# A change to a kernel

A Trainium2 kernel in raw Bass. Each change is traced through the code before it is run; then its result is given, and at the end why.

## The inputs

From the reference program:

~~~python
D_MODEL = 1024
BATCH = 1
SEQ = 128
DEPTH = 2
DEC_BATCH = 1
DEC_SEQ = 256
PAST_LEN = 128
GRID_W = 64
Q_BLOCK = 128
ROPE_THETA = 10000.0
RMS_EPS = 1e-6
LN_EPS = 1e-5
CONV_CH = D_MODEL // 2
CONV_WIDTH = 31
CONV_PAD = CONV_WIDTH // 2
HEAD_DIM = 64
GQA_HEADS = (D_MODEL // 2) // HEAD_DIM
GQA_KV_HEADS = 2
GQA_GROUP = GQA_HEADS // GQA_KV_HEADS
EVEN_SPLITS = [2 * CONV_CH, 2 * CONV_CH + GQA_HEADS * HEAD_DIM, 2 * CONV_CH + (GQA_HEADS + GQA_KV_HEADS) * HEAD_DIM]
EVEN_IN = 2 * CONV_CH + (GQA_HEADS + 2 * GQA_KV_HEADS) * HEAD_DIM
EVEN_OUT = CONV_CH + GQA_HEADS * HEAD_DIM
DIFF_HD = 64
DIFF_HEADS = (D_MODEL // 2) // (2 * DIFF_HD)
DIFF_W = DIFF_HEADS * 2 * DIFF_HD
LAMBDA_INIT = 0.8 - 0.6 * math.exp(-0.3 * 1)
MLA_HEADS = 8
MLA_NOPE = 64
MLA_ROPE = 32
MLA_QK = MLA_NOPE + MLA_ROPE
MLA_V = 64
MLA_Q_RANK = 256
MLA_KV_RANK = 128
ODD_SPLITS = [DIFF_W, 2 * DIFF_W, 3 * DIFF_W, 3 * DIFF_W + MLA_Q_RANK, 3 * DIFF_W + MLA_Q_RANK + MLA_KV_RANK]
~~~

The reference program's inputs, by name, type and shape:

~~~text
x_prompt: float32 [1, 128, 1024]
x_sample: float32 [1, 256, 1024]
cache_l0_gqa_k: float32 [1, 128, 2, 64]
cache_l0_gqa_v: float32 [1, 128, 2, 64]
cache_l1_diff_k: float32 [1, 128, 4, 2, 64]
cache_l1_diff_v: float32 [1, 128, 4, 128]
cache_l1_mla_ckv: float32 [1, 128, 128]
cache_l1_mla_krope: float32 [1, 128, 32]
c: float32 [1, 1024]
c_ctx: float32 [1024]
l0_ada_w: float32 [1024, 6144]
l0_ada_b: float32 [6144]
l0_norm1_g: float32 [1024]
l0_norm2_g: float32 [1024]
l0_w_in: float32 [1024, 1792]
l0_conv_dw_w: float32 [31, 512]
l0_conv_dw_b: float32 [512]
l0_conv_ln_g: float32 [512]
l0_conv_ln_b: float32 [512]
l0_q_norm_g: float32 [64]
l0_k_norm_g: float32 [64]
l0_w_out: float32 [1024, 1024]
l0_ffn_w1: float32 [1024, 2816]
l0_ffn_w3: float32 [1024, 2816]
l0_ffn_w2: float32 [2816, 1024]
l1_ada_w: float32 [1024, 6144]
l1_ada_b: float32 [6144]
l1_norm1_g: float32 [1024]
l1_norm2_g: float32 [1024]
l1_w_in: float32 [1024, 1952]
l1_diff_q_norm_g: float32 [64]
l1_diff_k_norm_g: float32 [64]
l1_lambda_q1: float32 [64]
l1_lambda_k1: float32 [64]
l1_lambda_q2: float32 [64]
l1_lambda_k2: float32 [64]
l1_diff_subln_g: float32 [128]
l1_mla_q_a_norm_g: float32 [256]
l1_mla_w_qb: float32 [256, 768]
l1_mla_kv_a_norm_g: float32 [128]
l1_mla_w_kvb: float32 [128, 1024]
l1_mla_q_norm_g: float32 [96]
l1_mla_k_norm_g: float32 [96]
l1_w_out: float32 [1024, 1024]
l1_router_w: float32 [1024, 8]
l1_moe_w1: float32 [8, 1024, 1408]
l1_moe_w3: float32 [8, 1024, 1408]
l1_moe_w2: float32 [8, 1408, 1024]
~~~

## The kernel

This version passes the check below. Parts that the changes do not touch are left out, as marked.

~~~python
import math
from contextlib import ExitStack
import numpy as np
import concourse.bass as bass
from concourse import mybir
F32 = mybir.dt.float32
F32R = mybir.dt.float32r
U32 = mybir.dt.uint32
ACT = mybir.ActivationFunctionType
ALU = mybir.AluOpType
AX = mybir.AxisListType
P = 128
D = 1024
KD = D // P
NT = 3
TOK = NT * P
NC = 512
CT = NC // P
CW = 31
PAD = CW // 2
CSEG = [(PAD, 0, P), (3 * PAD + P, P, 2 * P)]
CLEN = 4 * PAD + TOK
COUT = CLEN - 2 * PAD
HD = 64
DIFF_W = 512
MLA_H, NOPE, ROPE, VD, QR, KVR = 8, 64, 32, 64, 256, 128
QK = NOPE + ROPE
LAMBDA_INIT = 0.8 - 0.6 * math.exp(-0.3 * 1)
NE = 8
FE = 1408
FT = FE // P
FC = 4
FN = FE // FC
YC = 4
YN = D // YC
RMS_EPS = 1e-6
LN_EPS = 1e-5
R = 2
S = 2
SLOT = KD * FN
assert SLOT == FT * YN
AHEAD = S - 1
C_ID, C_LN = 0, 128
C_COS, C_SIN = 256, 384
C_COSR, C_SINR = 512, 576
C_SEL, C_SELB = 640, 642
C_IOTA, C_EPS = 898, 906
C_END = 908
def constants():
# ... lines 50 to 54 left out
    col = np.tile(np.arange(64), n // 64).astype(np.float32)
# ... lines 56 to 66 left out
    c[[0, 1, 4], C_SELB:C_SELB + P] = 1.0
    c[[2, 3, 4], C_SELB + P:C_SELB + 2 * P] = 1.0
    c[:, C_IOTA:C_IOTA + NE] = np.arange(NE)
    c[:, C_EPS] = RMS_EPS
    c[:, C_EPS + 1] = LN_EPS
    return c
def trunk_step(nc, A, out):
    ctx = ExitStack()
    with ctx:
        def sb(name, shape, dt=F32):
            return ctx.enter_context(nc.sbuf_tensor(name, shape, dt))
        def sem(name):
            return ctx.enter_context(nc.semaphore(name))
        x = sb("x", [P, NT, D])
        hTh = sb("hTh", [P, KD, TOK], F32R)
        hTl = sb("hTl", [P, KD, TOK], F32R)
        work = sb("work", [P, NT * FE])
        raw = sb("raw", [P, R, SLOT])
        Wh = sb("Wh", [P, S, SLOT], F32R)
        Wl = sb("Wl", [P, S, SLOT], F32R)
        gate_b = sb("gate_b", [P, 2, 2, D])
        cst = sb("cst", [P, C_END])
        hf = sb("hf", [P, 2, TOK])
        scr = sb("scr", [P, 1024])
        csil = sb("csil", [P, 2 * KD])
        chl = sb("chl", [P, KD, P], F32R)
# ... lines 93 to 97 left out
        comb = sb("comb", [P, NT, NE])
        comb_e = sb("comb_e", [P, NT])
        mx8 = sb("mx8", [P, NT, 8])
        ix8 = sb("ix8", [P, NT, 8], U32)
        ix8f = sb("ix8f", [P, NT, 8])
        rt = sb("rt", [P, 64])
        marks = sb("marks", [P, 64])
        cckv = sb("cckv", [P, KVR])
        ckr = sb("ckr", [P, ROPE])
        def phase(*specs):
            with ExitStack() as own:
                return [own.enter_context(nc.sbuf_tensor(n, s, d)) for n, s, d in specs]
        stage, stage_w = phase(("stage", [P, P], F32), ("stage_w", [P, P], F32))
# ... lines 111 to 113 left out
            ("qT0", [P, 4, TOK], F32), ("kT0", [P, 4 * P], F32), ("PT0", [P, 2, TOK], F32),
            ("ck0", [P, P], F32), ("cv0", [P, P], F32))
        gTh, gTl = phase(("gTh", [P, FT, TOK], F32R), ("gTl", [P, FT, TOK], F32R))
        zd, qT1, kT1, PT1, cdk, cdv = phase(
            ("zd", [P, NT, 3 * DIFF_W], F32), ("qT1", [P, 4, TOK], F32), ("kT1", [P, 4, 4 * P], F32),
            ("PT1", [P, 2, TOK], F32), ("cdk", [P, DIFF_W], F32), ("cdv", [P, DIFF_W], F32))
        kv, kT2, qT2, PT2 = phase(
            ("kv", [P, 4, 1024], F32), ("kT2", [P, 8, 4 * P], F32), ("qT2", [P, 8, TOK], F32),
            ("PT2", [P, 2, TOK], F32))
        xn = work[:, 0:NT * D].rearrange("p (t n) -> p t n", t=NT)
        gt = work[:, :].rearrange("p (t n) -> p t n", t=NT)
        zm = work[:, 0:NT * 416].rearrange("p (t n) -> p t n", t=NT)
        ktmp = work[:, 1248:2784].rearrange("p (b n) -> p b n", b=2)
        osb = work[:, 1248:1760]
        od = work[:, 1760:2016]
# ... lines 129 to 132 left out
        ident = cst[:, C_ID:C_ID + P]
# ... lines 134 to 136 left out
        G = {}
        at = 0
# ... lines 139 to 145 left out
        V_N = {(0, 0): 16, (0, 1): 24, (1, 0): 32, (1, 1): 40}
        V_DWB, V_LNG, V_LNB = 48, 52, 56
        psA = [ctx.enter_context(nc.psum_tensor(f"psA{i}", [P, 512], F32)) for i in range(3)]
        psB = [ctx.enter_context(nc.psum_tensor(f"psB{i}", [P, 512], F32)) for i in range(3)]
        psT = [ctx.enter_context(nc.psum_tensor(f"psT{i}", [P, 512], F32)) for i in range(2)]
# ... lines 151 to 153 left out
        def unit(kt, n, *pieces):
            units.append((pieces, kt, n))
        base = {}
        for l in range(2):
# ... lines 158 to 180 left out
            for j in range(YC):
                unit(KD, YN, (0, w_out[:, :, j * YN:(j + 1) * YN]))
            if l == 1:
                base["router"] = len(units)
                unit(KD, NE, (0, rows(A["l1_router_w"])))
            base["ffn", l] = len(units)
            for i in range(2 if l == 0 else NE):
                for j in range(3 * FC):
                    unit(KD if j < 2 * FC else FT, FN if j < 2 * FC else YN, (0, None))
        n_units = len(units)
        ffn_w = [
            (A["l0_ffn_w1"].rearrange("(k p) (e n) -> e p k n", p=P, e=2),
             A["l0_ffn_w3"].rearrange("(k p) (e n) -> e p k n", p=P, e=2),
# ... lines 194 to 198 left out
        landed, count = [], [0] * R
        for u, (pieces, _, _) in enumerate(units):
            count[u % R] += 16 * len(pieces)
            landed.append(count[u % R])
        def raw_of(u):
            _, kt, n = units[u]
            return raw[:, u % R, 0:kt * n]
        def hi_of(u):
            _, kt, n = units[u]
            return Wh[:, u % S, 0:kt * n]
        def lo_of(u):
            _, kt, n = units[u]
            return Wl[:, u % S, 0:kt * n]
        def by_k(view, u):
            return view.rearrange("p (k n) -> p k n", k=units[u][1])
        first = {}
        groups = {"A": 0, "B": 0, "T": 0}
        def takes(name, a=0, b=0, t=0):
            first[name] = dict(groups)
            groups["A"] += a
            groups["B"] += b
            groups["T"] += t
        takes("setup", t=2)
        for l in range(2):
# ... lines 223 to 236 left out
                takes("prep2", t=14)
                takes("attend2", a=24, b=3, t=24 + NT)
            takes(("out", l), b=NT * YC)
            takes(("norm", l, 1), t=KD)
            if l == 1:
                takes("router", b=NT)
            k = 2 if l == 0 else NE
            takes(("ffn", l), a=12 * k, b=24 * k, t=FT * k)
        raw_landed = [sem(f"raw_landed{i}") for i in range(R)]
        hi_ready = sem("hi_ready")
        lo_ready = sem("lo_ready")
        psA_full, psA_free = sem("psA_full"), sem("psA_free")
        psB_full, psB_free = sem("psB_full"), sem("psB_free")
        psT_full, psT_free = sem("psT_full"), sem("psT_free")
# ... lines 251 to 273 left out
        x_added = sem("x_added")
# ... lines 275 to 277 left out
        comb_ready = sem("comb_ready")
        logit_e = sem("logit_e")
        router_in = sem("router_in")
        lam_in = sem("lam_in")
        lam_e = sem("lam_e")
        gT_hi = sem("gT_hi")
        conv_chain = sem("conv_chain")
        def wait(eng, s, v):
            if not isinstance(v, int) or v > 0:
                eng.wait_ge(s, v)
        H, at = {}, 0
        for name, n in (("norm0", KD), ("att0", NT), ("conv", CT), ("norm1", KD), ("norm2", KD),
                        ("att1", NT), ("latT", 3), ("att2", NT), ("norm3", KD)):
            H[name] = at
            at += n
        last_group = {}
        for l in range(2):
            for u in range(24):
                last_group[base["ada", l] + u] = ("B", first["ada", l]["B"] + u)
            for j in range(YC):
                last_group[base["out", l] + j] = ("B", first["out", l]["B"] + NT * j + NT - 1)
            f = first["ffn", l]
            for i in range(2 if l == 0 else NE):
                for j in range(3 * FC):
                    if j < 2 * FC and j % 2 == 0:
                        g = ("A", f["A"] + 12 * i + NT * (j // 2) + NT - 1)
                    elif j < 2 * FC:
                        g = ("B", f["B"] + 24 * i + NT * (j // 2) + NT - 1)
                    else:
# ... lines 307 to 319 left out
        TGROUPS = {2: (0, 1), 4: (2, 3, 4), 6: (5, 6, 7), 8: (8, 9, 10)}
# ... lines 321 to 323 left out
            return first[f"attend{a}"]["T"] + s + sum(otile_at(t) <= s for t in range(NT - 1))
        def otgroup(a, t):
            f = first[f"attend{a}"]["T"]
            return f + otile_at(t) + t if t < NT - 1 else f + 8 * NT + NT - 1
        def ckvT(h):
            return h[:, 6:8, :].rearrange("p a b -> p (a b)")[:, 0:4 * P]
        def yv(c):
            return cpad[:, c, 0:TOK]
        qm = work[:, 1248:3552].rearrange("p (t n) -> p t n", t=NT)
        SS, RT, RC = 96, 112, 128
        def keys_of(t):
            return [0] if t == 0 else [1, 2, 3]
        def key_cols(t):
            return (0, P) if t == 0 else (P, 4 * P)
        def head0(s):
# ... lines 339 to 356 left out
        ATT = [
# ... lines 358 to 361 left out
        NS = 8 * NT
# ... lines 363 to 369 left out
        def _(sp):
            def load(u, i=0, j=0, view=None):
                _, kt, n = units[u + j]
                wait(sp, lo_ready, u + j + 12 * i - R + 1)
                dst = by_k(raw_of(u + j), u + j)
                if view is not None:
                    sp.dma_start(dst, view).then_inc(raw_landed[(u + j) % R], 16)
                    return
                pieces = units[u + j][0]
                for c, src in pieces:
                    sp.dma_start(dst[:, :, c:c + n // len(pieces)], src).then_inc(raw_landed[(u + j) % R], 16)
            def load_ffn(l, i):
                w1, w3, w2 = ffn_w[l]
                for j in range(3 * FC):
                    if j < 2 * FC:
                        c = j // 2
                        view = (w1, w3)[j % 2][i, :, :, c * FN:(c + 1) * FN]
                    else:
                        c = j - 2 * FC
                        view = w2[i, :, :, c * YN:(c + 1) * YN]
                    load(base["ffn", l], i, j, view)
            sp.dma_start(stage[0:KD, :], A["c_ctx"].rearrange("(k p) -> k p", p=P)).then_inc(const_in, 16)
            sp.dma_start(stage[KD:2 * KD, :], A["c"].rearrange("b (k p) -> (b k) p", p=P)).then_inc(const_in, 16)
            sp.dma_start(cst[:, :], A["consts"]).then_inc(const_in, 16)
            for (l, w), r in V_N.items():
                sp.dma_start(stage[r:r + KD, :],
                             A[f"l{l}_norm{w + 1}_g"].rearrange("(k p) -> k p", p=P)).then_inc(const_in, 16)
            for name, r in (("l0_conv_dw_b", V_DWB), ("l0_conv_ln_g", V_LNG), ("l0_conv_ln_b", V_LNB)):
                sp.dma_start(stage[r:r + CT, :], A[name].rearrange("(k p) -> k p", p=P)).then_inc(const_in, 16)
            sp.dma_start(stage_w[0:CW * CT, :],
                         A["l0_conv_dw_w"].rearrange("w (k p) -> (w k) p", p=P)).then_inc(const_in, 16)
            for l in range(2):
                for u in range(base["ada", l], base["ffn", l]):
                    load(u)
                with sp.Fori(0, 2 if l == 0 else NE) as i:
                    load_ffn(l, i)
            sp.wait_ge(x_added, 12 * (2 + 2 + NE))
            sp.dma_start(out[0][0], x[:, 0, :]).then_inc(y_out, 16)
            sp.dma_start(out[1][0].rearrange("(t p) n -> p t n", p=P), x[:, 1:NT, :]).then_inc(y_out, 16)
            sp.wait_ge(y_out, 32)
            sp.wait_ge(state_out, 16 * 6)
        @block.gpsimd
        def _(pool):
            pool.dma_start(x[:, 0, :], A["x_prompt"][0]).then_inc(x_in, 16)
            pool.dma_start(x[:, 1:NT, :], A["x_sample"][0].rearrange("(t p) n -> p t n", p=P)).then_inc(x_in, 16)
            for name, view in G.items():
                pool.dma_start(view, A[name].partition_broadcast(P)).then_inc(gains_in, 16)
            pool.dma_start(cckv[:, :], A["cache_l1_mla_ckv"][0]).then_inc(cache_in, 16)
            pool.dma_start(ckr[:, :], A["cache_l1_mla_krope"][0]).then_inc(cache_in, 16)
            def bias_row(l):
                wait(pool, psB_free, first["ada", l]["B"])
                pool.wait_ge(psT_full, first["ada", l]["T"])
                pool.dma_start(mrow[4:5, :], A[f"l{l}_ada_b"].rearrange("(a n) -> a n", a=1)).then_inc(bias_in, 16)
            def mods_done(l):
                pool.wait_ge(psB_free, first["mods", l]["B"] + 8)
                pool.wait_ge(psT_free, first["mods", l]["T"] + 1)
            def add(b, i=0):
                for j in range(YC):
                    for t in range(NT):
                        pool.wait_ge(psB_free, b + j * NT + t + 1 + 24 * i)
                        dst = x[:, t, j * YN:(j + 1) * YN]
                        pool.tensor_tensor(dst, dst, ytmp[:, t, :], ALU.add).then_inc(x_added, 1)
            bias_row(0)
            mods_done(0)
            pool.dma_start(ck0[:, :], A["cache_l0_gqa_k"].rearrange("b s h d -> (b s) (h d)")).then_inc(cache_in, 16)
            pool.dma_start(cv0[:, :], A["cache_l0_gqa_v"].rearrange("b s h d -> (b s) (h d)")).then_inc(cache_in, 16)
            pool.memset(cpad[:, :, :], 0.0).then_inc(pool_chain, 1)
            pool.wait_ge(z_ready, 1)
            pool.dma_start(out[2].rearrange("b s h d -> (b s) (h d)"), zq[:, 0, 512:640]).then_inc(state_out, 16)
            pool.dma_start(out[3].rearrange("b s h d -> (b s) (h d)"), zq[:, 0, 640:768]).then_inc(state_out, 16)
            add(first["out", 0]["B"])
            with pool.Fori(0, 2) as i:
                add(first["ffn", 0]["B"] + 12, i)
            bias_row(1)
            mods_done(1)
            pool.dma_start(cdk[:, :], A["cache_l1_diff_k"].rearrange("b s h j d -> (b s) (h j d)")).then_inc(cache_in, 16)
            pool.dma_start(cdv[:, :], A["cache_l1_diff_v"].rearrange("b s h d -> (b s) (h d)")).then_inc(cache_in, 16)
            pool.wait_ge(state_out, 32)
            pool.wait_ge(z_ready, 4)
            pool.dma_start(out[4].rearrange("b s h j d -> (b s) (h j d)"), zd[:, 0, 512:1024]).then_inc(state_out, 16)
            pool.dma_start(out[5].rearrange("b s h d -> (b s) (h d)"), zd[:, 0, 1024:1536]).then_inc(state_out, 16)
            pool.wait_ge(state_out, 64)
            pool.wait_ge(z_ready, 7)
            pool.dma_start(out[6][0], zm[:, 0, QR:QR + KVR]).then_inc(state_out, 16)
            pool.dma_start(out[7][0], zm[:, 0, QR + KVR:416]).then_inc(state_out, 16)
            add(first["out", 1]["B"])
            with pool.Fori(0, NE) as i:
                add(first["ffn", 1]["B"] + 12, i)
        @block.scalar
        def _(act):
            chain = [0]
            def link(ins):
                chain[0] += 1
                ins.then_inc(act_chain, 1)
                act.wait_ge(act_chain, chain[0])
            def split_hi(u, i=0, per=12):
# ... lines 466 to 470 left out
                elif not isinstance(i, int):
                    act.wait_ge(psB_full, last_group[u - S + per][1] + 1 + per * (i - 1))
                act.copy(hi_of(u), raw_of(u)).then_inc(hi_ready, 1)
            def step(u):
                if u + AHEAD < n_units:
# ... lines 476 to 526 left out
            def ffn(l):
                u0, f, k = base["ffn", l], first["ffn", l], (2 if l == 0 else NE)
                act.wait_ge(state_out, 32)
                with act.Fori(0, k) as i:
                    for j in range(3 * FC):
                        if j + AHEAD < 3 * FC:
                            split_hi(u0 + j + AHEAD, i)
                        elif l == 0:
                            split_hi(u0 + j + AHEAD, i)
                        else:
                            with act.If(i < k - 1):
                                split_hi(u0 + j + AHEAD, i)
                        if j < 2 * FC and j % 2 == 0:
                            for t in range(NT):
                                g = f["A"] + NT * (j // 2) + t
                                act.wait_ge(psA_full, g + 1 + 12 * i)
                                act.activation(gt[:, t, j // 2 * FN:(j // 2 + 1) * FN], psA[g % 3][:, 0:FN],
                                               ACT.Silu).then_inc(psA_free, 1)
                        for q in TGROUPS.get(j, ()):
                            act.wait_ge(psT_full, f["T"] + q + 1 + FT * i)
                            act.copy(gTh[:, q, :], psT[q % 2][:, 0:TOK]).then_inc(gT_hi, 1)
# ... lines 548 to 591 left out
            for q in range(3):
                k = first["latT"]["T"] + q
                act.wait_ge(psT_full, k + 1)
                dst = hTh[:, 4 + q, :] if q < 2 else ckvT(hTh)
                act.copy(dst, psT[k % 2][:, 0:TOK if q < 2 else 4 * P]).then_inc(hT_hi, 1)
            for j in range(4):
                step(base["lat", 1] + j)
# ... lines 599 to 601 left out
            for j in range(YC):
                step(base["out", 1] + j)
            norm()
            step(base["router"])
            act.wait_ge(router_in, 1)
            act.activation(rt[:, 4:7], rt[:, 0:3], ACT.Exp).then_inc(logit_e, 1)
            ffn(1)
        @block.tensor
        def _(pe):
            def free_a(g, i=0, per=12):
                if g >= 3:
                    pe.wait_ge(psA_free, g - 2 + per * i)
            def free_b(g, i=0, per=24):
                if g >= 3:
                    pe.wait_ge(psB_free, g - 2 + per * i)
            def free_t(g):
                if g >= 2:
                    pe.wait_ge(psT_free, g - 1)
            def split_products(o, pairs):
                n = len(pairs)
# ... lines 622 to 848 left out
            for n in range(14):
# ... lines 850 to 852 left out
                for j in range(4):
                    h = n % 2 * 4 + j
                    src = qm[:, t, h * QK:(h + 1) * QK] if n < 6 else ktmp[:, t % 2, h * QK:(h + 1) * QK]
                    last = pe.transpose(psT[(g0 + n) % 2][0:QK, j * P:(j + 1) * P], src, ident)
                last.then_inc(psT_full, 1)
            pe.wait_ge(psT_free, g0 + 14)
            attend(2)
            out_projection(1)
            norm(1, 1)
            pe.wait_ge(hT_lo, H["norm3"] + KD)
            unit_b(base["router"], first["router"]["B"], (hTh, hTl))
            ffn(1)
        @block.vector
        def _(dve):
            chain = [0]
            def link(ins):
                chain[0] += 1
                ins.then_inc(dve_chain, 1)
                dve.wait_ge(dve_chain, chain[0])
            def split_lo(u, i=0, per=12):
                dve.wait_ge(hi_ready, u + 1 + per * i)
                dve.tensor_tensor(lo_of(u), raw_of(u), hi_of(u).bitcast(F32), ALU.subtract).then_inc(lo_ready, 1)
            def step(u):
                if u + AHEAD < n_units:
# ... lines 877 to 1295 left out
            g = first["router"]["B"]
            dve.wait_ge(psB_full, g + NT)
            for t in range(NT):
                b = psB[(g + t) % 3][:, 0:NE]
                link(dve.max(mx8[:, t, :], b))
                dve.max_index(ix8[:, t, :], mx8[:, t, :], b).then_inc(psB_free, 1)
            dve.wait_ge(psB_free, g + NT)
            link(dve.tensor_copy(ix8f[:, :, :], ix8[:, :, :]))
            dve.tensor_tensor(rt[:, 0:3], mx8[:, :, 1], mx8[:, :, 0], ALU.subtract).then_inc(router_in, 1)
            dve.wait_ge(logit_e, 1)
            link(dve.tensor_scalar(rt[:, 8:11], rt[:, 4:7], 1.0, None, ALU.add))
            link(dve.reciprocal(rt[:, 12:15], rt[:, 8:11]))
            link(dve.tensor_tensor(rt[:, 16:19], rt[:, 12:15], rt[:, 4:7], ALU.mult))
            iota = cst[:, C_IOTA:C_IOTA + NE]
            for t in range(NT):
                link(dve.tensor_scalar(rt[:, 24:32], iota, ix8f[:, t, 0:1], rt[:, 12 + t:13 + t],
                                       ALU.is_equal, ALU.mult))
                link(dve.tensor_scalar(rt[:, 32:40], iota, ix8f[:, t, 1:2], rt[:, 16 + t:17 + t],
                                       ALU.is_equal, ALU.mult))
                link(dve.tensor_tensor(comb[:, t, :], rt[:, 24:32], rt[:, 32:40], ALU.add))
            ffn(1, 48, 2 * FT)
_OUTS = [(1, P, D), (1, 2 * P, D), (1, P, 2, HD), (1, P, 2, HD), (1, P, 4, 2, HD), (1, P, 4, 2 * HD),
         (1, P, KVR), (1, P, ROPE)]
def kernel(**inputs):
    import concourse.bacc as _bacc
    from concourse.bass_utils import run_bass_kernel_spmd as _run
    nc = _bacc.Bacc("TRN2", target_bir_lowering=False, num_devices=1)
    arrays = {f"in_{n}": np.ascontiguousarray(a) for n, a in inputs.items()}
    arrays["in_consts"] = constants()
    A = {n[3:]: nc.dram_tensor(n, a.shape, mybir.dt.from_np(a.dtype), kind="ExternalInput").ap()
         for n, a in arrays.items()}
    out = [nc.dram_tensor(f"out_{i}", s, F32, kind="ExternalOutput").ap() for i, s in enumerate(_OUTS)]
    trunk_step(nc, A, out)
    r = _run(nc, [arrays], core_ids=[0])
    return tuple(r.results[0][f"out_{i}"] for i in range(len(_OUTS)))
~~~

## The check

Each version is built for the chip and then run in the instruction-level simulator with its race detector on. The run must end, and the outputs must be finite and agree with the reference within bounds. A version can fail by a data race, a semaphore race, a deadlock, NaN or inf, wrong values, a read of memory that it has not written, or a refusal by the build. The simulator fills memory that was never written with NaN and refuses most reads of bytes that still belong to an earlier tile. The race detector takes semaphore waits and drains, with what follows from them, as order. Queue order serves between TensorE's matmuls and transposes, except in the row-tile case below; on another engine it does not order a compute instruction's write after an earlier compute instruction's read, whatever the distance. It also counts as data races, when nothing orders them, two engines on one PSUM bank and 32-partition quadrant, reads included; two matmuls from different row tiles of one tiling mode into one bank and quadrant; and two Pool instructions in which different Q7 cores both read or both write the same 16 partitions, the cores being counted from each operand's start partition. A wait on an engine's compute instruction covers its earlier compute instructions. Most reads of SBUF or PSUM bytes last written under another tensor's name are refused, padding included.

## Change 1, to the kernel above

~~~diff
--- before.py
+++ after.py
@@ -6,6 +6,7 @@
 F32 = mybir.dt.float32
 F32R = mybir.dt.float32r
 U32 = mybir.dt.uint32
+I32 = mybir.dt.int32
 ACT = mybir.ActivationFunctionType
 ALU = mybir.AluOpType
 AX = mybir.AxisListType
@@ -37,9 +38,18 @@
 LN_EPS = 1e-5
 R = 2
 S = 2
-SLOT = KD * FN
-assert SLOT == FT * YN
+SLOT = 3072
+assert SLOT >= KD * FN == FT * YN
 AHEAD = S - 1
+HALVES = 6 * FC
+HSLOTS = 4
+HSLOT = R * SLOT // HSLOTS
+HALF_K = [(0, 4), (4, 8)], [(0, 6), (6, 11)]
+EXTRA = 5
+JOB_A, JOB_B, JOB_T = 8, 20, 6
+W2_AT = (4, 5, 9, 13)
+ADD_AT = (6, 10, 14, 17)
+assert HSLOT >= 6 * YN and HALVES % HSLOTS == 0
 C_ID, C_LN = 0, 128
 C_COS, C_SIN = 256, 384
 C_COSR, C_SINR = 512, 576
@@ -70,6 +80,9 @@
     c[:, C_EPS] = RMS_EPS
     c[:, C_EPS + 1] = LN_EPS
     return c
+def job_constants():
+    return np.concatenate([np.triu(np.ones((P, P))), np.ones((P, P)),
+                           np.tile(np.arange(P), (P, 1))], axis=1).astype(np.float32)
 def trunk_step(nc, A, out):
     ctx = ExitStack()
     with ctx:
@@ -81,9 +94,9 @@
         hTh = sb("hTh", [P, KD, TOK], F32R)
         hTl = sb("hTl", [P, KD, TOK], F32R)
         work = sb("work", [P, NT * FE])
-        raw = sb("raw", [P, R, SLOT])
-        Wh = sb("Wh", [P, S, SLOT], F32R)
-        Wl = sb("Wl", [P, S, SLOT], F32R)
+        raw = sb("raw", [P, R * SLOT])
+        Wh = sb("Wh", [P, S * SLOT], F32R)
+        Wl = sb("Wl", [P, S * SLOT], F32R)
         gate_b = sb("gate_b", [P, 2, 2, D])
         cst = sb("cst", [P, C_END])
         hf = sb("hf", [P, 2, TOK])
@@ -101,6 +114,11 @@
         ix8 = sb("ix8", [P, NT, 8], U32)
         ix8f = sb("ix8f", [P, NT, 8])
         rt = sb("rt", [P, 64])
+        mask = sb("mask", [P, NT, NE])
+        slot = sb("slot", [P, NT, NE + 1])
+        slot_e = sb("slot_e", [P, NT])
+        jobs = sb("jobs", [P, 112])
+        jobs_i = sb("jobs_i", [P, 8], I32)
         marks = sb("marks", [P, 64])
         cckv = sb("cckv", [P, KVR])
         ckr = sb("ckr", [P, ROPE])
@@ -117,9 +135,13 @@
         zd, qT1, kT1, PT1, cdk, cdv = phase(
             ("zd", [P, NT, 3 * DIFF_W], F32), ("qT1", [P, 4, TOK], F32), ("kT1", [P, 4, 4 * P], F32),
             ("PT1", [P, 2, TOK], F32), ("cdk", [P, DIFF_W], F32), ("cdv", [P, DIFF_W], F32))
-        kv, kT2, qT2, PT2 = phase(
-            ("kv", [P, 4, 1024], F32), ("kT2", [P, 8, 4 * P], F32), ("qT2", [P, 8, TOK], F32),
-            ("PT2", [P, 2, TOK], F32))
+        kv, kT2, qT2 = phase(
+            ("kv", [P, 4, 1024], F32), ("kT2", [P, 8, 4 * P], F32), ("qT2", [P, 8, TOK], F32))
+        PT2 = hf
+        toks_h, toks_l, mTh, mTl, yh, yl, pick, pickT, jcst = phase(
+            ("toks_h", [P, NT, D], F32R), ("toks_l", [P, NT, D], F32R), ("mTh", [P, FT, P], F32R),
+            ("mTl", [P, FT, P], F32R), ("yh", [P, 2, YN], F32R), ("yl", [P, 2, YN], F32R),
+            ("pick", [P, NT, P], F32R), ("pickT", [P, TOK], F32R), ("jcst", [P, 3 * P], F32))
         xn = work[:, 0:NT * D].rearrange("p (t n) -> p t n", t=NT)
         gt = work[:, :].rearrange("p (t n) -> p t n", t=NT)
         zm = work[:, 0:NT * 416].rearrange("p (t n) -> p t n", t=NT)
@@ -184,7 +206,7 @@
                 base["router"] = len(units)
                 unit(KD, NE, (0, rows(A["l1_router_w"])))
             base["ffn", l] = len(units)
-            for i in range(2 if l == 0 else NE):
+            for i in range(2 if l == 0 else 0):
                 for j in range(3 * FC):
                     unit(KD if j < 2 * FC else FT, FN if j < 2 * FC else YN, (0, None))
         n_units = len(units)
@@ -202,13 +224,16 @@
             landed.append(count[u % R])
         def raw_of(u):
             _, kt, n = units[u]
-            return raw[:, u % R, 0:kt * n]
+            at = u % R * SLOT
+            return raw[:, at:at + kt * n]
         def hi_of(u):
             _, kt, n = units[u]
-            return Wh[:, u % S, 0:kt * n]
+            at = u % S * SLOT
+            return Wh[:, at:at + kt * n]
         def lo_of(u):
             _, kt, n = units[u]
-            return Wl[:, u % S, 0:kt * n]
+            at = u % S * SLOT
+            return Wl[:, at:at + kt * n]
         def by_k(view, u):
             return view.rearrange("p (k n) -> p k n", k=units[u][1])
         first = {}
@@ -240,8 +265,12 @@
             takes(("norm", l, 1), t=KD)
             if l == 1:
                 takes("router", b=NT)
-            k = 2 if l == 0 else NE
-            takes(("ffn", l), a=12 * k, b=24 * k, t=FT * k)
+            if l == 0:
+                takes(("ffn", l), a=12 * 2, b=24 * 2, t=FT * 2)
+            else:
+                takes("tables", b=1)
+                takes("tokens", a=2 * NT, b=2 * NT)
+                takes("jobs")
         raw_landed = [sem(f"raw_landed{i}") for i in range(R)]
         hi_ready = sem("hi_ready")
         lo_ready = sem("lo_ready")
@@ -282,6 +311,17 @@
         lam_e = sem("lam_e")
         gT_hi = sem("gT_hi")
         conv_chain = sem("conv_chain")
+        half_landed = [sem(f"half_landed{i}") for i in range(HSLOTS)]
+        half_hi = sem("half_hi")
+        half_lo = sem("half_lo")
+        half_used = sem("half_used")
+        mask_ready = sem("mask_ready")
+        table_ready = sem("table_ready")
+        jcst_in = sem("jcst_in")
+        place_ready = sem("place_ready")
+        pick_ready = sem("pick_ready")
+        pick_part = sem("pick_part")
+        y_hi = sem("y_hi")
         def wait(eng, s, v):
             if not isinstance(v, int) or v > 0:
                 eng.wait_ge(s, v)
@@ -296,8 +336,8 @@
                 last_group[base["ada", l] + u] = ("B", first["ada", l]["B"] + u)
             for j in range(YC):
                 last_group[base["out", l] + j] = ("B", first["out", l]["B"] + NT * j + NT - 1)
-            f = first["ffn", l]
-            for i in range(2 if l == 0 else NE):
+            for i in range(2 if l == 0 else 0):
+                f = first["ffn", l]
                 for j in range(3 * FC):
                     if j < 2 * FC and j % 2 == 0:
                         g = ("A", f["A"] + 12 * i + NT * (j // 2) + NT - 1)
@@ -329,6 +369,38 @@
             return h[:, 6:8, :].rearrange("p a b -> p (a b)")[:, 0:4 * P]
         def yv(c):
             return cpad[:, c, 0:TOK]
+        def half_shape(h):
+            (k0, k1), n = HALF_K[h >= 4 * FC][h % 2], (FN if h < 4 * FC else YN)
+            return k0, k1, n
+        def half_of(t, h):
+            k0, k1, n = half_shape(h)
+            at = h % HSLOTS * HSLOT
+            return t[:, at:at + (k1 - k0) * n]
+        def used_signal(h, n):
+            j = h // 2
+            if h % 2 == 0:
+                return half_used, 3 * FC * n + j + 1
+            if j >= 2 * FC:
+                return psB_full, first["jobs"]["B"] + W2_AT[j - 2 * FC] + 1 + JOB_B * n
+            if j % 2:
+                return psB_full, first["jobs"]["B"] + j // 2 + 1 + JOB_B * n
+            return psA_full, first["jobs"]["A"] + FC + j // 2 + 1 + JOB_A * n
+        JT = {2: ((1, (0,)), (2, (1,))), 4: ((3, (2, 3, 4)),), 6: ((4, (5, 6, 7)),), 8: ((5, (8, 9, 10)),)}
+        psAj, psBj = psA[0:2], psB + psA[2:3]
+        ytj = scr[:, 0:4 * YN].rearrange("p (b n) -> p b n", b=4)
+        picked = [h[:, :, 0:P] for h in (hTh, hTl)]
+        gj = work[:, 0:FE]
+        def over_jobs(eng, body):
+            with eng.Fori(0, NE) as i:
+                body(i, True)
+            return further_jobs(eng, body)
+        def further_jobs(eng, body):
+            eng.wait_ge(table_ready, 1)
+            more = eng.value_load(jobs_i[0:1, 0:1], min_val=0, max_val=EXTRA)
+            with eng.Fori(0, EXTRA) as i:
+                with eng.If(i < more):
+                    body(i, False)
+            return more
         qm = work[:, 1248:3552].rearrange("p (t n) -> p t n", t=NT)
         SS, RT, RC = 96, 112, 128
         def keys_of(t):
@@ -398,12 +470,41 @@
                 sp.dma_start(stage[r:r + CT, :], A[name].rearrange("(k p) -> k p", p=P)).then_inc(const_in, 16)
             sp.dma_start(stage_w[0:CW * CT, :],
                          A["l0_conv_dw_w"].rearrange("w (k p) -> (w k) p", p=P)).then_inc(const_in, 16)
-            for l in range(2):
-                for u in range(base["ada", l], base["ffn", l]):
-                    load(u)
-                with sp.Fori(0, 2 if l == 0 else NE) as i:
-                    load_ffn(l, i)
-            sp.wait_ge(x_added, 12 * (2 + 2 + NE))
+            def load_half(e, h, n, wait_for=None):
+                k0, k1, cols = half_shape(h)
+                j = h // 2
+                w1, w3, w2 = ffn_w[1]
+                c = (j // 2 if j < 2 * FC else j - 2 * FC) * cols
+                view = (w2 if j >= 2 * FC else (w1, w3)[j % 2])[e, :, k0:k1, c:c + cols]
+                if wait_for is None:
+                    sp.wait_ge(half_lo, h + 1 - HSLOTS + HALVES * n)
+                sp.dma_start(half_of(raw, h).rearrange("p (k n) -> p k n", k=k1 - k0),
+                             view).then_inc(half_landed[h % HSLOTS], 16)
+            for u in range(base["ada", 0], base["ffn", 0]):
+                load(u)
+            with sp.Fori(0, 2) as i:
+                load_ffn(0, i)
+            for u in range(base["ada", 1], n_units):
+                load(u)
+            sp.wait_ge(lo_ready, n_units)
+            for h in range(HSLOTS):
+                load_half(0, h, 0, "split")
+            def job(i, one_each):
+                if one_each:
+                    for h in range(HSLOTS, HALVES):
+                        load_half(i, h, i)
+                    for h in range(HSLOTS):
+                        load_half(i + 1, h, i + 1)
+                else:
+                    e = sp.value_load(jobs_i[0:1, bass.ds(i + 1, 1)], min_val=0, max_val=NE - 1)
+                    for h in range(HALVES):
+                        load_half(e, h, i + NE)
+            with sp.Fori(0, NE - 1) as i:
+                job(i, True)
+            for h in range(HSLOTS, HALVES):
+                load_half(NE - 1, h, NE - 1)
+            more = further_jobs(sp, job)
+            sp.wait_ge(x_added, 12 * (2 + 2 + NE) + 12 * more)
             sp.dma_start(out[0][0], x[:, 0, :]).then_inc(y_out, 16)
             sp.dma_start(out[1][0].rearrange("(t p) n -> p t n", p=P), x[:, 1:NT, :]).then_inc(y_out, 16)
             sp.wait_ge(y_out, 32)
@@ -453,8 +554,16 @@
             pool.dma_start(out[6][0], zm[:, 0, QR:QR + KVR]).then_inc(state_out, 16)
             pool.dma_start(out[7][0], zm[:, 0, QR + KVR:416]).then_inc(state_out, 16)
             add(first["out", 1]["B"])
-            with pool.Fori(0, NE) as i:
-                add(first["ffn", 1]["B"] + 12, i)
+            pool.dma_start(jcst[:, :], A["job_consts"]).then_inc(jcst_in, 16)
+            def job(i, one_each):
+                n = i if one_each else i + NE
+                for c in range(YC):
+                    for t in range(NT):
+                        b = first["jobs"]["B"] + ADD_AT[c] + t
+                        pool.wait_ge(psB_free, b + 1 + JOB_B * n)
+                        dst = x[:, t, c * YN:(c + 1) * YN]
+                        pool.tensor_tensor(dst, dst, ytj[:, (NT * c + t) % 4, :], ALU.add).then_inc(x_added, 1)
+            over_jobs(pool, job)
         @block.scalar
         def _(act):
             chain = [0]
@@ -605,7 +714,63 @@
             step(base["router"])
             act.wait_ge(router_in, 1)
             act.activation(rt[:, 4:7], rt[:, 0:3], ACT.Exp).then_inc(logit_e, 1)
-            ffn(1)
+            for q in range(2 * NT):
+                g = first["tokens"]["A"] + q
+                act.wait_ge(psA_full, g + 1)
+                act.copy(toks_h[:, q // 2, q % 2 * 512:(q % 2 + 1) * 512], psA[g % 3][:, :]).then_inc(psA_free, 1)
+            def split_half(h, n):
+                k0, k1, cols = half_shape(h)
+                act.wait_ge(half_landed[h % HSLOTS], 16 * (h // HSLOTS + 1) + 16 * (HALVES // HSLOTS) * n)
+                act.copy(half_of(Wh, h), half_of(raw, h)).then_inc(half_hi, 1)
+            def gathered(n):
+                for q in range(4):
+                    act.wait_ge(psA_full, first["jobs"]["A"] + q + 1 + JOB_A * n)
+                    act.copy(picked[q // 2][:, q % 2 * 4:q % 2 * 4 + 4, :],
+                             psAj[q % 2][:, :].rearrange("p (f n) -> p f n", f=4)).then_inc(psA_free, 1)
+            def job(i, one_each):
+                n = i if one_each else i + NE
+                f = first["jobs"]
+                if not one_each:
+                    act.wait_ge(psB_full, f["B"] + JOB_B * n)
+                    for h in range(HSLOTS - 1):
+                        split_half(h, n)
+                    gathered(n)
+                for h in range(HALVES):
+                    j = h // 2
+                    ahead = h + HSLOTS - 1
+                    act.wait_ge(*used_signal(h - 1, n) if h else used_signal(HALVES - 1, n - 1))
+                    if ahead < HALVES:
+                        split_half(ahead, n)
+                    elif one_each:
+                        with act.If(i < NE - 1):
+                            split_half(ahead - HALVES, n + 1)
+                    if h == 4 * FC:
+                        transposed(j, n)
+                        if one_each:
+                            with act.If(i < NE - 1):
+                                gathered(n + 1)
+                    if h % 2 == 0:
+                        continue
+                    if j < 2 * FC and j % 2 == 0:
+                        g = FC + j // 2
+                        act.wait_ge(psA_full, f["A"] + g + 1 + JOB_A * n)
+                        act.activation(gj[:, j // 2 * FN:(j // 2 + 1) * FN], psAj[g % 2][:, 0:FN],
+                                       ACT.Silu).then_inc(psA_free, 1)
+                        transposed(j, n)
+                    elif j >= 2 * FC:
+                        c = j - 2 * FC
+                        act.wait_ge(psB_full, f["B"] + W2_AT[c] + 1 + JOB_B * n)
+                        act.copy(yh[:, c % 2, :], psBj[W2_AT[c] % 4][:, 0:YN]).then_inc(y_hi, 1)
+            def transposed(j, n):
+                for g, tiles in JT.get(j, ()):
+                    act.wait_ge(psT_full, first["jobs"]["T"] + g + 1 + JOB_T * n)
+                    act.copy(mTh[:, tiles[0]:tiles[-1] + 1, :],
+                             psT[g % 2][:, 0:P * len(tiles)].rearrange("p (f n) -> p f n", f=len(tiles))
+                             ).then_inc(gT_hi, 1)
+            for h in range(HSLOTS - 1):
+                split_half(h, 0)
+            gathered(0)
+            over_jobs(act, job)
         @block.tensor
         def _(pe):
             def free_a(g, i=0, per=12):
@@ -861,7 +1026,106 @@
             norm(1, 1)
             pe.wait_ge(hT_lo, H["norm3"] + KD)
             unit_b(base["router"], first["router"]["B"], (hTh, hTl))
-            ffn(1)
+            for part, banks, full_sem, free in ((hTh, psA, psA_full, free_a), (hTl, psB, psB_full, free_b)):
+                g0 = first["tokens"]["A" if part is hTh else "B"]
+                for q in range(2 * NT):
+                    if part is hTl and q == 0:
+                        g = first["tables"]["B"]
+                        pe.wait_ge(mask_ready, 1)
+                        pe.wait_ge(jcst_in, 16)
+                        free(g)
+                        for t in range(NT):
+                            for r in range(t + 1):
+                                pe.matmul(psB[g % 3][:, t * NE:(t + 1) * NE], jcst[:, P:2 * P] if r < t else
+                                          jcst[:, 0:P], mask[:, r, :], start=(r == 0), stop=(r == t))
+                        for t in range(NT):
+                            last = pe.matmul(psB[g % 3][:, NT * NE:(NT + 1) * NE], jcst[:, P:2 * P], mask[:, t, :],
+                                             start=(t == 0), stop=(t == NT - 1))
+                        last.then_inc(psB_full, 1)
+                    g = g0 + q
+                    free(g)
+                    for k in range(4):
+                        last = pe.transpose(banks[g % 3][:, k * P:(k + 1) * P],
+                                            part[:, q % 2 * 4 + k, q // 2 * P:(q // 2 + 1) * P].bitcast(F32), ident)
+                    last.then_inc(full_sem, 1)
+            f = first["jobs"]
+            pe.wait_ge(psA_free, f["A"])
+            pe.wait_ge(psB_free, f["B"])
+            pe.wait_ge(psT_free, f["T"])
+            def gather(n):
+                pe.wait_ge(pick_ready, n + 1)
+                for q in range(4):
+                    pe.wait_ge(psA_free, f["A"] + q - 1 + JOB_A * n)
+                    src = (toks_h, toks_l)[q // 2]
+                    for k in range(4):
+                        c = (q % 2 * 4 + k) * P
+                        for t in range(NT):
+                            last = pe.matmul(psAj[q % 2][:, k * P:(k + 1) * P], src[:, t, c:c + P], pick[:, t, :],
+                                             start=(t == 0), stop=(t == NT - 1))
+                    last.then_inc(psA_full, 1)
+            def turn(j, n):
+                pe.wait_ge(psB_free, f["B"] + j // 2 + JOB_B * n)
+                for g, tiles in JT.get(j, ()):
+                    pe.wait_ge(psT_free, f["T"] + g - 1 + JOB_T * n)
+                    for k, q in enumerate(tiles):
+                        last = pe.transpose(psT[g % 2][:, k * P:(k + 1) * P], gj[:, q * P:(q + 1) * P], ident)
+                    last.then_inc(psT_full, 1)
+            def half_products(h, n, bank, free_sem, free_at, full_sem, stat):
+                k0, k1, cols = half_shape(h)
+                wh, wl = (half_of(w, h).rearrange("p (k n) -> p k n", k=k1 - k0) for w in (Wh, Wl))
+                pe.wait_ge(half_lo, h + 1 + HALVES * n)
+                if h % 2 == 0:
+                    pe.wait_ge(free_sem, free_at)
+                o = bank[:, 0:cols]
+                for k in range(k0, k1):
+                    pe.matmul(o, stat[0][:, k, :], wh[:, k - k0, :], start=(k == 0), stop=False)
+                    pe.matmul(o, stat[0][:, k, :], wl[:, k - k0, :], start=False, stop=False)
+                    last = pe.matmul(o, stat[1][:, k, :], wh[:, k - k0, :], start=False,
+                                     stop=(h % 2 == 1 and k == k1 - 1))
+                last.then_inc(full_sem if h % 2 else half_used, 1)
+            def give_back(c, n):
+                pe.wait_ge(psB_free, f["B"] + W2_AT[c] + 1 + JOB_B * n)
+                for t in range(NT):
+                    b = ADD_AT[c] + t
+                    pe.wait_ge(psB_free, f["B"] + b - 3 + JOB_B * n)
+                    o, at = psBj[b % 4][:, 0:YN], pickT[:, t * P:(t + 1) * P]
+                    pe.matmul(o, at, yh[:, c % 2, :], start=True, stop=False)
+                    pe.matmul(o, at, yl[:, c % 2, :], start=False, stop=True).then_inc(psB_full, 1)
+            def job(i, one_each):
+                n = i if one_each else i + NE
+                if not one_each:
+                    gather(n)
+                pe.wait_ge(psA_free, f["A"] + FC + JOB_A * n)
+                for h in range(HALVES):
+                    j = h // 2
+                    if j >= 2 * FC:
+                        if h == 4 * FC + 1:
+                            pe.wait_ge(psT_free, f["T"] + JOB_T + JOB_T * n)
+                        b = W2_AT[j - 2 * FC]
+                        half_products(h, n, psBj[b % 4], psB_free, f["B"] + b - 3 + JOB_B * n, psB_full, (mTh, mTl))
+                    elif j % 2:
+                        b = j // 2
+                        half_products(h, n, psBj[b % 4], psB_free, f["B"] + b - 3 + JOB_B * n, psB_full, picked)
+                    else:
+                        a = FC + j // 2
+                        half_products(h, n, psAj[a % 2], psA_free, f["A"] + a - 1 + JOB_A * n, psA_full, picked)
+                    if h == 1:
+                        pe.wait_ge(psT_free, f["T"] - 1 + JOB_T * n)
+                        for t in range(NT):
+                            last = pe.transpose(psT[0][:, t * P:(t + 1) * P], pick[:, t, :].bitcast(F32), ident)
+                        last.then_inc(psT_full, 1)
+                    if h % 2 and j < 2 * FC and j in JT:
+                        turn(j, n)
+                    if h == 4 * FC:
+                        turn(j, n)
+                        if one_each:
+                            with pe.If(i < NE - 1):
+                                gather(n + 1)
+                    if h % 2 and j > 2 * FC:
+                        give_back(j - 2 * FC - 1, n)
+                give_back(YC - 1, n)
+            gather(0)
+            over_jobs(pe, job)
         @block.vector
         def _(dve):
             chain = [0]
@@ -1308,12 +1572,130 @@
             link(dve.tensor_tensor(rt[:, 16:19], rt[:, 12:15], rt[:, 4:7], ALU.mult))
             iota = cst[:, C_IOTA:C_IOTA + NE]
             for t in range(NT):
-                link(dve.tensor_scalar(rt[:, 24:32], iota, ix8f[:, t, 0:1], rt[:, 12 + t:13 + t],
-                                       ALU.is_equal, ALU.mult))
+                link(dve.tensor_scalar(rt[:, 40:48], iota, ix8f[:, t, 0:1], None, ALU.is_equal))
+                link(dve.scalar_tensor_tensor(out=mask[:, t, :], in0=iota, scalar=ix8f[:, t, 1:2], in1=rt[:, 40:48],
+                                              op0=ALU.is_equal, op1=ALU.add))
+                link(dve.tensor_scalar(rt[:, 24:32], rt[:, 40:48], rt[:, 12 + t:13 + t], None, ALU.mult))
                 link(dve.tensor_scalar(rt[:, 32:40], iota, ix8f[:, t, 1:2], rt[:, 16 + t:17 + t],
                                        ALU.is_equal, ALU.mult))
                 link(dve.tensor_tensor(comb[:, t, :], rt[:, 24:32], rt[:, 32:40], ALU.add))
-            ffn(1, 48, 2 * FT)
+            nothing().then_inc(mask_ready, 1)
+            g = first["tables"]["B"]
+            dve.wait_ge(psB_full, g + 1)
+            all_places = slot[:, :, 0:NE]
+            link(dve.tensor_tensor(all_places, psB[g % 3][:, 0:NT * NE].rearrange("p (t e) -> p t e", t=NT),
+                                   mask[:, :, :], ALU.mult))
+            link(dve.tensor_scalar(all_places, all_places, -1.0, None, ALU.add))
+            dve.tensor_copy(jobs[:, 0:NE], psB[g % 3][:, NT * NE:(NT + 1) * NE]).then_inc(psB_free, 1)
+            dve.wait_ge(psB_free, g + 1)
+            link(dve.tensor_scalar(jobs[:, 8:16], jobs[:, 0:8], P + 0.5, None, ALU.is_gt))
+            link(dve.scalar_tensor_tensor(out=jobs[:, 16:24], in0=jobs[:, 0:8], scalar=2 * P + 0.5,
+                                          in1=jobs[:, 8:16], op0=ALU.is_gt, op1=ALU.add))
+            for e in range(1, NE):
+                link(dve.tensor_tensor(jobs[:, 16 + e:17 + e], jobs[:, 15 + e:16 + e], jobs[:, 16 + e:17 + e],
+                                       ALU.add))
+            run = jobs[:, 16:24].unsqueeze(1).to_broadcast([P, EXTRA, NE])
+            below = jobs[:, 24:24 + EXTRA * NE].rearrange("p (j e) -> p j e", j=EXTRA)
+            link(dve.tensor_tensor(below, run, iota[:, 0:EXTRA].unsqueeze(2).to_broadcast([P, EXTRA, NE]),
+                                   ALU.is_le))
+            link(dve.tensor_copy(jobs[:, 64:65], jobs[:, 23:24]))
+            link(dve.tensor_reduce(jobs[:, 65:65 + EXTRA], below, AX.X, ALU.add))
+            link(dve.tensor_scalar(jobs[:, 65:65 + EXTRA], jobs[:, 65:65 + EXTRA], NE - 1.0, None, ALU.min))
+            link(dve.tensor_tensor(below, below, run, ALU.mult))
+            link(dve.tensor_reduce(jobs[:, 72:72 + EXTRA], below, AX.X, ALU.max))
+            link(dve.tensor_tensor(jobs[:, 80:80 + EXTRA], iota[:, 0:EXTRA], jobs[:, 72:72 + EXTRA], ALU.subtract))
+            link(dve.tensor_scalar(jobs[:, 88:88 + EXTRA], jobs[:, 80:80 + EXTRA], float(P), float(P),
+                                   ALU.mult, ALU.add))
+            dve.tensor_copy(jobs_i[:, 0:1 + EXTRA], jobs[:, 64:65 + EXTRA]).then_inc(table_ready, 1)
+            for q in range(2 * NT):
+                g = first["tokens"]["B"] + q
+                dve.wait_ge(psB_full, g + 1)
+                dve.tensor_copy(toks_l[:, q // 2, q % 2 * 512:(q % 2 + 1) * 512], psB[g % 3][:, :]).then_inc(psB_free, 1)
+            f = first["jobs"]
+            def choose(e, n, start):
+                if isinstance(e, int):
+                    src = slot[:, :, e]
+                else:
+                    src = slot[:, :, bass.ds(e, 1)].rearrange("p t e -> p (t e)")
+                dve.tensor_scalar(slot_e[:, :], src, start, None, ALU.subtract).then_inc(place_ready, 1)
+                dve.wait_ge(place_ready, n + 1)
+                for t in range(NT):
+                    ins = dve.tensor_scalar(pick[:, t, :], jcst[:, 2 * P:3 * P], slot_e[:, t:t + 1], None,
+                                            ALU.is_equal)
+                    ins.then_inc(pick_part if t < NT - 1 else pick_ready, 1)
+            def split_half(h, n):
+                dve.wait_ge(half_hi, h + 1 + HALVES * n)
+                dve.tensor_tensor(half_of(Wl, h), half_of(raw, h), half_of(Wh, h).bitcast(F32),
+                                  ALU.subtract).then_inc(half_lo, 1)
+            def turned(j, n):
+                for g, tiles in JT.get(j, ()):
+                    k = len(tiles)
+                    dve.wait_ge(gT_hi, 2 * FT + g + (JOB_T - 1) * n)
+                    c = slice(tiles[0], tiles[-1] + 1)
+                    dve.tensor_tensor(mTl[:, c, :], psT[g % 2][:, 0:P * k].rearrange("p (f n) -> p f n", f=k),
+                                      mTh[:, c, :].bitcast(F32), ALU.subtract).then_inc(psT_free, 1)
+            def given_back(c, n):
+                for t in range(NT):
+                    b = ADD_AT[c] + t
+                    dve.wait_ge(x_added, 48 + NT * c + t - 3 + 12 * n)
+                    dve.wait_ge(psB_full, f["B"] + b + 1 + JOB_B * n)
+                    dve.scalar_tensor_tensor(out=ytj[:, (NT * c + t) % 4, :], in0=psBj[b % 4][:, 0:YN],
+                                             scalar=comb_e[:, t:t + 1],
+                                             in1=gate_b[:, 1, 0 if t == 0 else 1, c * YN:(c + 1) * YN],
+                                             op0=ALU.mult, op1=ALU.mult).then_inc(psB_free, 1)
+            def job(i, one_each):
+                n = i if one_each else i + NE
+                if one_each:
+                    e = i
+                else:
+                    e = dve.value_load(jobs_i[0:1, bass.ds(i + 1, 1)], min_val=0, max_val=NE - 1)
+                    for h in range(HSLOTS - 1):
+                        split_half(h, n)
+                    choose(e, n, jobs[:, bass.ds(i + 88, 1)])
+                dve.wait_ge(psB_free, f["B"] + JOB_B * n)
+                dve.tensor_copy(comb_e[:, :], comb[:, :, bass.ds(e, 1)].rearrange("p t e -> p (t e)")
+                                ).then_inc(comb_ready, 1)
+                dve.wait_ge(comb_ready, n + 1)
+                for h in range(HALVES):
+                    j = h // 2
+                    ahead = h + HSLOTS - 1
+                    if ahead < HALVES:
+                        split_half(ahead, n)
+                    elif one_each:
+                        with dve.If(i < NE - 1):
+                            split_half(ahead - HALVES, n + 1)
+                    if h == 1:
+                        dve.wait_ge(psT_full, f["T"] + 1 + JOB_T * n)
+                        dve.tensor_copy(pickT[:, :], psT[0][:, 0:TOK]).then_inc(psT_free, 1)
+                    if h == 8 and one_each:
+                        with dve.If(i < NE - 1):
+                            dve.wait_ge(pick_ready, n + 1)
+                            choose(i + 1, n + 1, 0.0)
+                    if h == 4 * FC:
+                        turned(j, n)
+                    if h % 2 == 0:
+                        continue
+                    if j < 2 * FC and j % 2:
+                        c = j // 2
+                        dve.wait_ge(psA_free, f["A"] + FC + c + 1 + JOB_A * n)
+                        dve.wait_ge(psB_full, f["B"] + c + 1 + JOB_B * n)
+                        dst = gj[:, c * FN:(c + 1) * FN]
+                        dve.tensor_tensor(dst, dst, psBj[c % 4][:, 0:FN], ALU.mult).then_inc(psB_free, 1)
+                    elif j < 2 * FC:
+                        turned(j, n)
+                    else:
+                        c = j - 2 * FC
+                        dve.wait_ge(y_hi, c + 1 + YC * n)
+                        dve.tensor_tensor(yl[:, c % 2, :], psBj[W2_AT[c] % 4][:, 0:YN], yh[:, c % 2, :].bitcast(F32),
+                                          ALU.subtract).then_inc(psB_free, 1)
+                        if c > 0:
+                            given_back(c - 1, n)
+                given_back(YC - 1, n)
+            for h in range(HSLOTS - 1):
+                split_half(h, 0)
+            dve.wait_ge(jcst_in, 16)
+            choose(0, 0, 0.0)
+            over_jobs(dve, job)
 _OUTS = [(1, P, D), (1, 2 * P, D), (1, P, 2, HD), (1, P, 2, HD), (1, P, 4, 2, HD), (1, P, 4, 2 * HD),
          (1, P, KVR), (1, P, ROPE)]
 def kernel(**inputs):
@@ -1322,6 +1704,7 @@
     nc = _bacc.Bacc("TRN2", target_bir_lowering=False, num_devices=1)
     arrays = {f"in_{n}": np.ascontiguousarray(a) for n, a in inputs.items()}
     arrays["in_consts"] = constants()
+    arrays["in_job_consts"] = job_constants()
     A = {n[3:]: nc.dram_tensor(n, a.shape, mybir.dt.from_np(a.dtype), kind="ExternalInput").ap()
          for n, a in arrays.items()}
     out = [nc.dram_tensor(f"out_{i}", s, F32, kind="ExternalOutput").ap() for i, s in enumerate(_OUTS)]
~~~

### Trace

1. The hunks, in order.
- Constants: SLOT becomes 3072, HSLOT 2*3072/4 = 1536, HALVES 24; JOB_A/B/T are 8/20/6.
- `job_constants` and its DRAM input: triangle, ones, iota.
- raw, Wh, Wl become flat; mask, slot, slot_e, jobs, jobs_i are new; PT2 becomes hf; a new phase holds toks, mT, y, pick, pickT, jcst.
- Layer-1 ffn units are removed; takes gains tables, tokens, jobs; eleven semaphore names are added.
- Helpers: half_shape, used_signal, JT, psAj (2 banks), psBj (4 banks), over_jobs.
- SP loads halves; Pool adds with ADD_AT; ACT splits, gathers, transposes out; PE gathers, multiplies halves, gives back; DVE builds tables, picks, splits, gates.

2. Do the sizes and slots hold? KD*FN = 8*352 = 2816, and the largest half is 6*256 = 1536, which equals HSLOT. The phase peak falls from 48128 B (kv, with PT2) to 45056 B; the new phase takes 44544 B. The split buffers grow by 6144 B and the small tensors by about 0.7 KiB, so growth is near 3.8 KiB. The total cannot be formed, because lines 93 to 97 are left out.

3. Are the half loads ordered? Half h goes to slot h%4 after `half_lo` >= h-3+24n, so its raw predecessor has been split. For the first four, `sp.wait_ge(lo_ready, n_units)` comes first. At h=23 of job 0, job 1's half 3 needs 24; DVE's split of half 23 gives that. For n=8, h=0 asks 189 of 192. Each slot lands 6 times per job, matching 16*(h//4+1)+96n. This closes.

4. Is a Wh slot overwritten too soon? ACT at trip h waits for `used_signal(h - 1, n)` and then writes half h+3, in slot (h-1)%4, which half h-1 occupied. At h=13 that is the signal of half 12, `half_used` 12n+7, then half 16. DVE writes Wl after `half_hi`, which follows the same signal. At h=0, n=0 the wait is on an already past psB count, and slot 3 belongs to finished units. It closes.

5. Do the PSUM counts match? psB per job is b=0..3 for w3, 4, 5, 9, 13 for w2, 6-8, 10-12, 14-16, 17-19 for give_back: 20 groups. PE issues them in that order: w2 groups 4 and 5, give_back(0), group 9, give_back(1), group 13, give_back(2), give_back(3). Each reuse waits for b-3, the group four before. psA has 4 gathers and 4 w1 groups. psT has pickT and 5 JT groups, 6 in all. psA[2] changes role only after `pe.wait_ge(psA_free, f["A"])`.

6. Is pick rewritten while in use? DVE chooses job n+1 at h=8, after the h=1 wait on `psT_full`, which covers the PE transposes of pick and the earlier gather. pickT is rewritten only after `given_back(YC-1, n)` has seen the last give_back matmul, count 20n+20. slot_e is rewritten after `dve.wait_ge(pick_ready, n + 1)`. These close.

7. Are picked and yh reused safely? ACT rewrites hTh/hTl columns 0:128 at h=16 after `used_signal(15)`, which is psB_full of group 3, so PE's last use of picked is over. yh[0] is rewritten for c=2 after group 9 is full; give_back(0), groups 6-8, is earlier on PE, whose matmuls complete in program order. Pool adds wait on psB_free, and DVE reuses a ytj slot after `x_added` three behind the next write. Closed.

8. Is mT complete when PE multiplies by it? Half 16 is the first w2 half; `HALF_K` gives k 0..5, so PE reads mTh and mTl tiles 0 to 5. Tile 5 belongs to JT[6] = group 4, tiles (5, 6, 7). For job 0, PE runs as follows.
- h=13: half 13, then `turn(6)`: psB_free f.B+3, psT_free f.T+3, then three transposes into psT[0].
- h=14: half_lo 15 and psB_free f.B+0.
- h=15: half_lo 16.
- h=16: half_lo 17, psB_free f.B+1, then matmuls on tiles 0..5.
- Only after them does `turn(8)` wait psT_free f.T+4, and at h=17 `pe.wait_ge(psT_free, f["T"] + JOB_T + JOB_T * n)` asks for all six.

9. Does half_lo 17 imply group 4's evacuation? DVE splits halves 0-2 before the loop, then half h+3 at trip h. At h=13 it issues `split_half(16)`, whose increment is the 17th, and afterwards, in the same trip, `turned(6, n)` writes mTl tiles 5-7. So value 17 is reached before that write. `turned(4)` at h=9 is earlier, so tiles 2-4 are covered; tile 5 is not.

10. Does another edge cover it? ACT at h=13 likewise does `split_half(16)` before `transposed(6, n)`, which writes mTh tiles 5-7; hence half_hi 17, on which half_lo 17 rests, says nothing of that copy. PE's psT_free f.T+3 covers pickT and groups 1 and 2, not group 4. psB_free f.B+1 is chunk 0's multiply. No psA_free wait stands between h=13 and the h=16 matmuls. half_lo 18, at DVE's h=14, would come after `turned(6)`, but PE asks for it only at h=17, after the reads.

11. For a middle trip n=3 the numbers are half_lo 89, psT_free f.T+21 and psB_free f.B+61: the same gap. In the last job the order is unchanged. PE's reads of tile 5 are therefore unordered with ACT's write of mTh and DVE's write of mTl, in every job. The 24 matmuls of halves 14 and 15 may make the data arrive in time, but elapsed time is not a semaphore edge. The Trainium skill's overview says engines run in parallel and synchronize only through semaphores.

12. The remaining places, briefly. gT_hi starts at 2*FT = 22 and gains 5 per job, as DVE expects. toks, mask and slot are written before PE or DVE reads them: mask_ready, psB_free and pick_ready stand between. jobs_i is read after table_ready. Column NE of slot is excluded by `dve.If(i < NE - 1)`. GpSimd touches only x and scr in SBUF. No wait cycle appears: the gather of n+1 at h=16 needs pick_ready n+2, given at DVE's h=8.

13. Weighing: space is not decidable but growth is small, and the counts and tables hold. The missing edge at half 16 exists in the happens-before order on every schedule, from the first job. The forecast is a data race on tile 5 of mTh/mTl between PE's half-16 matmuls and the ACT and DVE evacuation of JT group 4; values would probably still be right.

Verdict before the run: it fails with a data race (chance of passing: 9 in 100).

### Result

The version failed with a data race.

~~~text
RaceCondition: Single-core race (core 0)
READ(mTh) without proper synchronization with prior op WRITE(mTh) which is Activation instruction #350, but this READ is only synchronized with Activation instructions through #348.
Prior Instruction I-1994 : ACT TensorCopy wait:S[psT_full]>=R[Activation_tmp_1991] out=[dt.float32r@mTh_set+640:[[1408, 128], [1, 384]]] in=[dt.float32@psT0_set:[[512, 128], [1, 384]]]  update:S[gT_hi]++1
Current Instruction I-7461 :  PE Matmult out=[dt.float32@psB0_set:[[512, 128], [1, 256]]] in=[dt.float32r@Wh_set+1280:[[6144, 128], [1, 256]], dt.float32r@mTh_set+640:[[1408, 128], [1, 128]]] start_tensor_calc=False stop_tensor_calc=False tile_size=(128, 128) tile_position=(0, 0) 
~~~

## Trying a fix

Steps 8 to 10 found this fault. Offset 640 in `mTh` is tile 5. I-1994, Activation #350, copies three tiles (384 columns) from `psT0`: group 4. I-7461, half 16's matmul, is ordered only through #348. It needs group 4's `psT_free` count, which covers both copies.

~~~diff
--- before.py
+++ after.py
@@ -1100,4 +1100,6 @@
                     j = h // 2
                     if j >= 2 * FC:
+                        if h == 4 * FC:
+                            pe.wait_ge(psT_free, f["T"] + JOB_T - 1 + JOB_T * n)
                         if h == 4 * FC + 1:
                             pe.wait_ge(psT_free, f["T"] + JOB_T + JOB_T * n)
~~~

Count f.T+5+6n is DVE's increment after group 4's `mTl` write, which itself waits `gT_hi` for the `mTh` copy, so half 16 is ordered after both. PE issued `turn(6)` at h=13, so no wait cycle arises; group 5 is not asked for until h=17. No space or counts change. Remaining risk is a second fault hidden behind this one, in the further jobs or left-out lines; the other waits recount correctly. Chance of passing: 84 in 100.

The patched version passed the check.

The run confirms the cause: with group 4's count asked for before half 16, no further race is reported (the patched version was not run on a chip). The patch cures the fault and keeps the whole change. It gives up an overlap, since half 16's matmuls on tiles 0 to 4 now wait for group 4 too. Another place to mend, which was not run, is DVE's trip, with `turned(j, n)` put before `split_half(ahead, n)`.

## Why change 1 failed

The deciding rule is the message's own: a read must be synchronized through the write it depends on, and a count raised earlier in the writer's trip does not reach that far. The skill's overview agrees that engines synchronize only through semaphores, so a chip could multiply stale tile data. Not run there; the intervening matmuls may hide it. Before the change each w2 unit held all `FT` tiles; its wait likely stood in left-out lines.

The trace in hindsight. The forecast was right. Steps 8 to 10 decided it, and the values recounted there and in step 11 hold: `half_lo` 17 and 89, `psT_free` f.T+3 and f.T+21, and 24 matmuls for halves 14 and 15.

Step 12 is false in "GpSimd touches only x and scr in SBUF": Pool also reads `jobs_i` through `over_jobs(pool, job)` and starts the DMA into `jcst`; both are ordered, by `table_ready` and `jcst_in`. Step 13's "values would probably still be right" is a guess, not run. Step 2's growth is slightly off: 6144 + 696 - 3072 is 3768 B, near 3.7 KiB, not 3.8. Its total rests on left-out lines; the result shows the build passed. The `mTl` half of the finding is not named by the message, but the wait in the patched version orders it as well.

To carry over. When a contraction is split into halves whose boundary cuts across groups of evacuated tiles, check for each half the last tile it reads and whether a wait before that half covers that tile's copy; a count raised earlier in the same producer trip does not.
